# A change to a kernel

A Trainium2 kernel in Tile. Each change is traced through the code before it is run; then its result is given, and at the end why.

## The inputs

From the reference program:

~~~python
D_MODEL = 1024
BATCH = 1
SEQ = 512
DEPTH = 2
HEAD_DIM = 64
A_GROUPS = ((128, 1), (512, 4), (2048, 16))
A_HEADS_PER_GROUP = 4
A_HEADS = A_HEADS_PER_GROUP * len(A_GROUPS)
A_WIDTH = A_HEADS * HEAD_DIM
B_HEADS = D_MODEL // HEAD_DIM
B_WIDTH = B_HEADS * HEAD_DIM
N_A = DEPTH // 2
N_B = DEPTH - N_A
D_FF = 2816
CONV_W = 3
ROPE_DIM = HEAD_DIM // 4
ROPE_THETA = 500000.0
BLK = 128
EPS = 1e-6
NEG = -1e30
kernel_name = "yoco_dilated_fox_convffn_trunk"
_drawn_inputs = setup_inputs
def setup_inputs(seed: int = 0) -> dict:
    key = jax.random.key(seed)
    ks = jax.random.split(key, 14)
    def nrm(k, shape, fan_in):
        return jax.random.normal(k, shape, jnp.float32) * fan_in ** -0.5
    return {
        "x": jax.random.normal(ks[0], (BATCH, SEQ, D_MODEL), jnp.float32),
        "norm_gains": 1.0 + 0.05 * jax.random.normal(ks[1], (DEPTH, 4, D_MODEL), jnp.float32),
        "w_qkv_a": nrm(ks[2], (N_A, D_MODEL, 3 * A_WIDTH), D_MODEL),
        "w_o_a": nrm(ks[3], (N_A, A_WIDTH, D_MODEL), A_WIDTH),
        "w_q_b": nrm(ks[4], (N_B, D_MODEL, B_WIDTH), D_MODEL),
        "w_o_b": nrm(ks[5], (N_B, B_WIDTH, D_MODEL), B_WIDTH),
        "kv_norm": 1.0 + 0.05 * jax.random.normal(ks[6], (D_MODEL,), jnp.float32),
        "w_kvf": nrm(ks[7], (D_MODEL, 2 * B_WIDTH + B_HEADS), D_MODEL),
        "b_f": 3.0 + 0.5 * jax.random.normal(ks[8], (B_HEADS,), jnp.float32),
        "w_up": nrm(ks[9], (DEPTH, D_MODEL, 2 * D_FF), D_MODEL),
        "conv_w": nrm(ks[10], (DEPTH, CONV_W, 2 * D_FF), CONV_W),
        "conv_b": 0.01 * jax.random.normal(ks[11], (DEPTH, 2 * D_FF), jnp.float32),
        "w_down": nrm(ks[12], (DEPTH, D_FF, D_MODEL), D_FF),
    }
def setup_inputs(seed=0):
    import zlib
    import numpy as np
    out = dict(_drawn_inputs(seed))
    spreads = {}
    factors = {'conv_b': 4.734}
    for name, (base, spread) in spreads.items():
        noise = np.random.default_rng([zlib.crc32(name.encode()), seed]).standard_normal(out[name].shape)
        drawn = base * np.exp(spread * noise) if base else spread * noise
        out[name] = __import__('jax').numpy.asarray(drawn.astype(out[name].dtype))
    for name, factor in factors.items():
        out[name] = (out[name] * factor).astype(out[name].dtype)
    return out
~~~

## The kernel

This version passes the check below. Parts that the changes do not touch are left out, as marked.

~~~python
from contextlib import ExitStack
from itertools import chain
import concourse.bass as bass
import concourse.tile as tile
from concourse import mybir
from concourse.masks import make_identity
from concourse._compat import with_exitstack
F32 = mybir.dt.float32
F32R = mybir.dt.float32r
BF16 = mybir.dt.bfloat16
AF = mybir.ActivationFunctionType
ALU = mybir.AluOpType
D = 1024
T = 512
NB = 4
KD = D // 128
HD = 64
DFF = 2816
NF = DFF // 128
# ... lines 20 to 27 stand in the diff
    def __init__(self, nc, new_raw, new_pair, pieces):
        self.nc, self.new_raw, self.new_pair, self.pieces = nc, new_raw, new_pair, pieces
        self.ahead, self.ahead_dma = 4, 2
        self.scales = {}
        self.raw, self.ready, self.half_done = {}, {}, []
        self.n_dma = self.n_split = self.n_get = 0
    def load(self, n):
        while self.n_dma < min(n, len(self.pieces)):
            raw = self.new_raw(self.n_dma)
            for dst, src in self.pieces[self.n_dma](raw):
                self.nc.sync.dma_start(dst, src)
            self.raw[self.n_dma] = raw
            self.n_dma += 1
    def high(self, minus=False):
        if self.n_split < len(self.pieces):
            self.load(self.n_split + 1 + self.ahead_dma)
            raw, pair = self.raw.pop(self.n_split), self.new_pair()
            scales = self.scales.get(self.n_split)
            if scales is None:
                self.nc.scalar.copy(pair[:, 0], raw)
            else:
                for i, g in enumerate(scales):
                    s = slice(i * 1024 // len(scales), (i + 1) * 1024 // len(scales))
                    self.nc.scalar.activation(pair[:, 0, s], raw[:, s], AF.Identity, scale=g)
            self.half_done.append((raw, pair))
            if minus:
                self.minus()
    def minus(self):
        raw, pair = self.half_done[-1]
        self.nc.scalar.activation(pair[:, 1], raw, AF.Copy, scale=-1.0)
    def low(self):
        if self.half_done:
            raw, pair = self.half_done.pop()
            scales = self.scales.get(self.n_split)
            if scales is None:
                self.nc.vector.tensor_tensor(pair[:, 1], raw, pair[:, 0].bitcast(F32), ALU.subtract)
            else:
                for i, g in enumerate(scales):
                    s = slice(i * 1024 // len(scales), (i + 1) * 1024 // len(scales))
                    self.nc.vector.scalar_tensor_tensor(pair[:, 1, s], raw[:, s], g, pair[:, 0, s].bitcast(F32),
                                                        ALU.mult, ALU.subtract)
            self.ready[self.n_split] = (pair[:, 0], pair[:, 1])
            self.n_split += 1
    def take(self, k):
        self.load(self.n_split + k + self.ahead_dma)
        raws = [self.raw.pop(self.n_split + i) for i in range(k)]
        self.n_split += k
        return raws
    def low_added(self):
        if self.half_done:
            raw, pair = self.half_done.pop()
# ... lines 79 to 81 left out
    def high_added(self):
        self.high(True)
        self.low_added()
# ... lines 85 to 88 left out
    def get(self):
        self.n_get += 1
        self.split(self.n_get + self.ahead - 1)
        return self.ready.pop(self.n_get - 1)
@with_exitstack
def trunk_kernel(ctx, tc, x, norm_gains, w_qkv_a, w_o_a, w_q_b, w_o_b, kv_norm, w_kvf, b_f,
                 w_up, conv_w, conv_b, w_down, rope, out):
# ... lines 96 to 99 left out
    p4 = ctx.enter_context(tc.tile_pool(name="p4", bufs=10))
    p2 = ctx.enter_context(tc.tile_pool(name="p2", bufs=8))
    sml = ctx.enter_context(tc.tile_pool(name="sml", bufs=6))
    psp = ctx.enter_context(tc.tile_pool(name="psp", bufs=8, space=bass.MemoryType.PSUM))
    def t8(shape, dt=F32, name="t8"):
        return p8.tile(shape, dt, tag="t8", name=name)
    def t4(shape, dt=F32, name="t4"):
        return p4.tile(shape, dt, tag="t4", name=name)
    def t2(shape, dt=F32, name="t2"):
        return p2.tile(shape, dt, tag="t2", name=name)
    def bank(shape, name="bank"):
        return psp.tile(shape, F32, tag="ps", name=name)
# ... lines 112 to 114 left out
    def cols(w, k0, nk, c0, nc_):
        return w[k0 * 128:(k0 + nk) * 128, c0:c0 + nc_].rearrange("(k p) c -> p k c", p=128)
    wqkv = w_qkv_a[0]
    pieces = []
    def add(f):
        pieces.append(f)
    for g in range(3):
        for s in range(4):
            def f(raw, g=g, s=s):
                v = raw.rearrange("p (k t c) -> p k t c", k=2, t=2)
                src = wqkv.rearrange("(k p) (t c) -> p k t c", p=128, c=256)
                return [(v[:, k], src[:, 2 * s + k, g:g + 4:3, :]) for k in range(2)]
            add(f)
        if g == 0:
            for s in range(2):
                add(lambda raw, s=s: [(raw.rearrange("p (k c) -> p k c", k=4),
                                       cols(wqkv, 4 * s, 4, 1536, 256))])
    for s in range(4):
        add(lambda raw, s=s: [(raw.rearrange("p (k c) -> p k c", k=2), cols(wqkv, 2 * s, 2, 1792, 512))])
    def add_rows(w, chunks):
        for kc in chunks:
# ... lines 136 to 146 stand in the diff
            add(lambda raw, j=j: [(raw, dT[l][j, :, 512:1536])])
        add_rows(w_down[l], range(1, NF, 2))
    add_rows(w_o_a[0], range(6))
    add_ffn(0)
    for hf in range(2):
        for s in range(4):
            add(lambda raw, hf=hf, s=s: [(raw.rearrange("p (k c) -> p k c", k=2),
                                          cols(w_kvf, 2 * s, 2, 1024 + hf * 512, 512))])
            if hf == 1 and s == 0:
                add_cols(w_q_b[0], 0)
        if hf == 0:
            for c in range(8):
                add_cols(w_kvf, c * 128)
    for c in range(1, 8):
        add_cols(w_q_b[0], c * 128)
# ... lines 162 to 164 left out
    def new_raw(n):
        if n >= 6:
            return t4([128, 1024], name="wraw")
        if n % 2 == 0:
            early.append(t8([128, 2, 1024], name="wearly"))
        return early[-1][:, n % 2]
    W = Weights(nc, new_raw, lambda: t8([128, 2, 1024], F32R, name="w"), pieces)
# ... lines 172 to 175 left out
    def load_gain(src, name):
        t = t4([128, D], name=name)
        sp.dma_start(t, bass.AP(tensor=src.tensor, offset=src.offset, ap=[[0, 128], [1, D]]))
        return t
# ... lines 180 to 182 left out
    sp.dma_start(g_row, norm_gains[0, 0].rearrange("(k p) -> k p", p=128))
    zero = t2([128, 512], BF16, name="zero")
    dve.memset(zero, 0.0)
    warm = bank([128, 512], name="warm")
# ... lines 187 to 221 left out
    same = cst.tile([128, 4], F32, name="same")
    def mm3(o, ah, al, bh, bl, first, last, shared=False):
# ... lines 224 to 226 left out
    def rstd_h(b, between=None):
# ... lines 228 to 231 left out
        act.activation(sd, ss, AF.Sqrt, bias=eps_t)
# ... lines 233 to 245 left out
    class Mix:
        def __init__(self, gain):
            self.gain, self.st = gain, {}
# ... lines 249 to 263 left out
        def add(self, b, parts=(slice(0, D),), done=None):
            _, m, sd, _ = self.st.pop(b)
            r = small(1, "rs")
            dve.reciprocal(r, sd)
            for s in parts:
                dve.scalar_tensor_tensor(h[:, b, s], m[:, s], r, h[:, b, s], ALU.mult, ALU.add)
                if done is not None:
                    done(s)
# ... lines 272 to 275 left out
    def transpose_in(b, xn, xT, between=None):
# ... lines 277 to 296 left out
    ALL, LO, HI = slice(0, 512), slice(0, 256), slice(256, 512)
    class Proj:
        def __init__(self, KC, R, get_act):
            self.KC, self.R, self.get_act = KC, R, get_act
            self.w, self.banks, self.done = {}, {}, set()
# ... lines 302 to 317 left out
        def finish(self, bd, ahead, hook=None):
# ... lines 319 to 339 left out
    class Boundary:
        order = (0, 1, 2, 3)
        narrow = False
        def __init__(self, gain_mix, gain_next, name):
            self.mix, self.gain_next, self.name = Mix(gain_mix), gain_next, name
            self.xn, self.r = {}, {}
            self.xT = None
# ... lines 347 to 363 left out
    class SharedBoundary(Boundary):
        order = (2, 3, 0, 1)
        def __init__(self, gain_mix, gains, name):
            super().__init__(gain_mix, None, name)
            self.gains = gains
# ... lines 369 to 410 left out
    class Final:
        order = (2, 3, 0, 1)
        narrow = True
        def __init__(self, gain_mix):
            self.mix = Mix(gain_mix)
        def out(self, b):
            self.mix.add(b, H2, lambda s: sp.dma_start(outv[b * 128:(b + 1) * 128, s], h[:, b, s]))
        def half(self, i, n, hf, o):
            self.mix.half(self.order[i], n, hf, o)
            if n:
                self.out(self.order[i])
        def part(self, b, n, o, c0):
            self.mix.part(b, n, o, slice(c0, c0 + o.shape[-1]), n == 2)
            if n == 2:
                self.out(b)
    def first_products(bd, n):
        bd.norm(3)
        outs = [bank([128, T], name="first") for _ in range(n)]
        ws = []
        for i, o in enumerate(outs):
            ws.append(W.get())
            feat_mm(ws[i], bd.xT, o, LO)
            if i == 0:
                bd.transpose(2)
            if i == 2:
                bd.transpose(3)
        for w, o in zip(ws, outs):
            feat_mm(w, bd.xT, o, HI)
        return outs
    def load_conv(l):
        rows = t2([44, 4, 128], name="cv_rows")
# ... lines 442 to 445 left out
    def conv_columns(rows):
        pc = bank([128, 4, 44], name="cv_ps")
        for j in range(4):
            pe.transpose(pc[:, j, :], rows[:, j, :], ident[:44, :44])
        cp = sml.tile([128, 4, 44], F32, tag="conv", name="conv", bufs=1)
        dve.tensor_copy(cp, pc)
        return cp
    def down_sums(pairs, place, queue, lag, behind):
        live, n = [], len(pairs)
        for i in range(n + lag + behind):
            if i < n:
                l, j = pairs[i]
                a, b = place()
                live.append((a, b))
# ... lines 460 to 463 left out
            if 0 <= i - lag < n:
                a, b = live[i - lag]
                dve.tensor_tensor(a[:, 0:512], a[:, 512:1024], a[:, 0:512], ALU.subtract)
                dve.tensor_tensor(a[:, 512:1024], b[:, 0:512], a[:, 512:1024], ALU.subtract)
                dve.tensor_tensor(b[:, 0:512], b[:, 0:512], a[:, 0:512], ALU.subtract)
                dve.tensor_tensor(b[:, 512:1024], b[:, 512:1024], b[:, 0:512], ALU.subtract)
            i -= lag + behind
            if i >= 0:
                l, j = pairs[i]
                for q, t in enumerate(live[i]):
                    queue.dma_start(dT[l][j, :, q * 1024:q * 1024 + 1024], t)
            yield
    def in_one():
        t = t8([128, 2, 1024], name="dsums")
# ... lines 478 to 513 stand in the diff
            v = [t8([128, 4, T], name=f"xsum{i}") for i in range(2)]
            for i in range(2):
                pool.tensor_tensor(v[i], xT[0][i].bitcast(F32), xT[1][i].bitcast(F32), ALU.add)
            yield
            dve.tensor_tensor(v[0][:, :, LO], v[0][:, :, HI], v[0][:, :, LO], ALU.subtract)
            dve.tensor_tensor(v[0][:, :, HI], v[1][:, :, HI], v[0][:, :, HI], ALU.subtract)
            yield
            dve.tensor_tensor(v[1][:, :, HI], v[1][:, :, HI], v[0][:, :, LO], ALU.subtract)
            dve.tensor_tensor(v[1][:, :, LO], v[1][:, :, LO], v[1][:, :, HI], ALU.subtract)
            yield
            for X, src in ((XA, v[0]), (XB, v[1])):
                X += [t8([128, 4, T], F32R, name="xsh"), t8([128, 4, T], F32R, name="xsl")]
                for k in (0, 2):
# ... lines 527 to 593 stand in the diff
        def pair_load(j):
            if j < ND:
                acts[j] = k = t8([128, 1024], name="dact")
                sp.dma_start(k[:, 0:512], hD[2 * j])
                sp.dma_start(k[:, s2_], hD[2 * j + 1, :, 256:512])
        def pair_sums(j):
            pair_load(j + 1)
            k = acts[j]
            dve.tensor_tensor(k[:, s3_], k[:, a11], k[:, s1_], ALU.subtract)
            dve.tensor_tensor(k[:, s1_], k[:, s1_], k[:, s2_], ALU.add)
            dve.tensor_tensor(k[:, s2_], k[:, s1_], k[:, a11], ALU.subtract)
            pool.dma_start(sD[j], k[:, s2_])
        def pair_highs(j):
            raws[j] = [*W.take(2), acts.pop(j)]
            one[j] = [t8([128, 2, 1024], F32R, name="w") for _ in range(3)]
            for w, r in zip(one[j], raws[j]):
                act.copy(w[:, 0], r)
        def pair_lows(j):
            for w, r in zip(one[j], raws.pop(j)):
                dve.tensor_tensor(w[:, 1], r, w[:, 0].bitcast(F32), ALU.subtract)
        def load_two(j):
            if j < ND:
                later2[j] = k, r4 = t4([128, 768], name="dact2"), t2([128, 512], name="dt4")
# ... lines 617 to 619 left out
        def pair_two(j):
            if j >= ND:
                return
            r1, = W.take(1)
            load_two(j + 1)
            k, r4 = later2.pop(j)
            w, ac = t8([128, 2, 1024], F32R, name="w"), t8([128, 2048], F32R, name="w")
            t4l = t2([128, 512], F32R, name="dt4l")
            act.copy(w[:, 0], r1)
            dve.tensor_tensor(k[:, 0:256], k[:, 256:512], k[:, 0:256], ALU.subtract)
            act.copy(ac[:, 1536:2048], r4)
            act.copy(ac[:, 0:768], k)
            dve.tensor_tensor(w[:, 1], r1, w[:, 0].bitcast(F32), ALU.subtract)
            dve.tensor_tensor(t4l, r4, ac[:, 1536:2048].bitcast(F32), ALU.subtract)
            dve.tensor_tensor(ac[:, 768:1536], k, ac[:, 0:768].bitcast(F32), ALU.subtract)
# ... lines 635 to 637 left out
        def product_of(o, a, q, w, c, bp, first=False):
# ... lines 639 to 662 left out
        def p_1(j, bp):
            p_11(j, bp)
            p_12(j, bp)
        def run(steps):
            for _ in steps:
                pass
        def down(nxt, ahead):
# ... lines 670 to 697 left out
            last = range(ND - LAST, ND)
            for j in range(2, ND - 2):
                for bp in range(2):
                    p_21(j, bp)
                if 2 <= j - 2 < ND - LAST - 2:
                    p_1(j - 2, 0)
                    p_1(j - 2, 1)
                    two.pop(j - 2)
                pair_two(j + 3)
            W.n_get += 3 * ND
            for i, b in enumerate(nxt.order):
                if ahead and i < 3:
                    W.split(W.n_split + 1)
                if b >= 2:
                    nxt.half(i, 0, 1, db[b, 1])
                    for j in range(ND - 2, ND):
                        p_21(j, b - 2)
                    nxt.half(i, 1, 0, db[b, 0])
                    for bp in range(2):
                        p_1(last[0] - 2 + i, bp)
                    if ahead and i == 1:
                        W.split(W.n_split + 1)
                    continue
                narrow = nxt.narrow and i == NB - 1
                for j in last:
                    p_11(j, b, slice(0, 256) if narrow else slice(0, 512))
                if narrow:
                    nxt.part(b, 0, db[b, 0][:, 0:256], 0)
                else:
                    nxt.half(i, 0, 0, db[b, 0])
                for j in last:
                    p_12(j, b)
                if not narrow:
                    nxt.half(i, 1, 1, db[b, 1])
                    continue
                nxt.part(b, 1, db[b, 1], 512)
                for j in last:
                    p_11(j, b, slice(256, 512))
                nxt.part(b, 2, db[b, 0][:, 256:512], 256)
        def half_mm(o, w, x, s, start):
            for k in range(4):
                mm3(o, w[:, 0, k, :], w[:, 1, k, :], x[0][:, k, s], x[1][:, k, s], start and k == 0, k == 3, True)
        def up(w, o, kcs):
            wh, wl = (t.rearrange("p (k c) -> p k c", k=8) for t in w)
            for kc in kcs:
                bh, bl = xs(xT, kc, ALL)
                mm3(o, wh[:, kc, :], wl[:, kc, :], bh, bl, kc == 0, kc == KD - 1)
        base = W.n_get
        first = first_products(bd, 4)
# ... lines 747 to 858 stand in the diff
    st0 = sml.tile([128, 4, 8], F32, tag="st0", name="st0", bufs=1)
    st = sml.tile([128, 3, 4, 8], F32, tag="st", name="st", bufs=1)
    xT = new_xT("xa")
    xP = new_xT("xp")
    rt = sml.tile([128, 2, 4], F32, tag="rt", name="rt", bufs=1)
    rd = tc.dram_tile([T], F32, name="rd")
    def rstd0(b):
        ss, sd = small(1, "s1"), small(1, "sd")
        junk = t2([128, D], BF16, name="junk")
        act.activation(junk, h[:, b, :], AF.Square, scale=1.0 / 32, accum_out=ss)
        act.activation(sd, ss, AF.Sqrt, bias=eps_t)
# ... lines 870 to 877 left out
    def reorder(*blocks):
        for i in range(2):
            for b in blocks:
                for part in range(2):
                    src = by_fourth(xT[part][i][:, :, b * 128:b * 128 + 128])
                    dst = xP[part][i].rearrange("p k (r l) -> p k r l", r=4)[:, :, :, b * 32:b * 32 + 32]
                    pool.tensor_copy(dst, src.bitcast(F32))
    def ax(g, b, kc):
        return xs(xP if g else xT, kc, slice(b * 128, b * 128 + 128))
    qks, qkT, PT, V = {}, {}, {}, {}
    def qk_post(g, b, o):
        if b == 0:
            qks[g] = t8([128, 4, 8, HD], name=f"qk{g}")
        qk = qks[g][:, b]
        act.activation(qk.rearrange("p a d -> p (a d)"), o, AF.Identity, scale=factor(g, b))
        tu = t2([128, 2, 8, 16], name="tu")
# ... lines 894 to 897 left out
        pool.tensor_tensor(tu[:, 0], qk[:, :, 0:16], c2, ALU.mult)
        pool.tensor_tensor(tu[:, 1, :, 0:8], qk[:, :, 8:16], s_lo, ALU.mult)
        pool.tensor_tensor(tu[:, 1, :, 8:16], qk[:, :, 0:8], s_hi, ALU.mult)
# ... lines 901 to 910 left out
    def softmax(g, b, hd, s, mask, p):
        keep = st[:, g, b] if g else st0[:, b]
        dve.tensor_tensor_reduce(p, s, mask, -0.125, BIG, ALU.add, ALU.min, keep[:, hd:hd + 1])
        act.activation(p, p, AF.Exp, bias=keep[:, hd:hd + 1], scale=-1.0, accum_out=keep[:, 4 + hd:5 + hd])
# ... lines 915 to 1008 left out
    def v_proj0(between):
        banks = []
# ... lines 1011 to 1029 left out
    W.ahead = 1
# ... lines 1031 to 1103 left out
    W.ahead = 4
# ... lines 1105 to 1109 left out
    def wide_proj(g, name, post, between):
        banks = [bank([128, T], name=name) for _ in range(4)]
# ... lines 1112 to 1143 left out
    W.ahead = 3
# ... lines 1145 to 1165 left out
    grow = t2([16, 128], name="g_rows")
    sp.dma_start(grow[0:8, :], kv_norm.rearrange("(k p) -> k p", p=128))
    sp.dma_start(grow[8:16, :], norm_gains[1, 0].rearrange("(k p) -> k p", p=128))
    gcol = sml.tile([128, 16], F32, tag="gcol", name="gcol", bufs=1)
    cp = []
    def late():
        combine(2, 0)
        combine(2, 1)
        cp.append(conv_columns(rows))
        pg = bank([128, 16], name="g_ps")
        pe.transpose(pg, grow, ident[:16, :16])
        dve.tensor_copy(gcol, pg)
    bd = Boundary(load_gain(norm_gains[0, 1], "gain01"), load_gain(norm_gains[0, 2], "gain02"), "xb")
    Proj(6, 4, lambda kc: (OT[kc // 2][:, 0, kc % 2, :], OT[kc // 2][:, 1, kc % 2, :])).finish(bd, 4, late)
    wf = t2([128, 8, 16], name="wf")
    sp.dma_start(wf, w_kvf[:, 2048:2064].rearrange("(k p) c -> p k c", p=128))
    wfp = sml.tile([128, 8, 48], F32R, tag="wfp", name="wfp", bufs=1)
    dve.memset(wfp[:, :, 16:32].bitcast(F32), 0.0)
    dve.tensor_copy(wfp[:, :, 0:16], wf)
# ... lines 1185 to 1192 stand in the diff
        return own, slice(64 - 64 * hh, 128 - 64 * hh)
    def keys(c):
        o = bank([128, T], name="k_ps")
        feat_mm(W.get(), bd2.xT, o, ALL)
        if c % 2 == 0:
            kst[c // 2] = t8([128, 4, T], F32R, name=f"kst{c // 2}")
        ts = [kst[(2 * c + hh) // 4][:, (2 * c + hh) % 4, :] for hh in range(2)]
        for hh in range(2):
            own, _ = halves(hh)
            act.copy(ts[hh][own], o[own])
        for hh in range(2):
            own, other = halves(hh)
            dve.tensor_tensor(ts[hh][other], o[own], ts[hh][own].bitcast(F32), ALU.subtract)
    c8 = t2([16, T], name="c8")
    def gates():
        fo = bank([48, T], name="f_ps")
        for kc in range(KD):
            for part in range(2):
                pe.matmul(fo, wfp[:, kc, :], xs(bd2.xT, kc, ALL)[part], start=kc + part == 0,
                          stop=kc + part == KD)
        z = t2([16, T], name="z")
        act.activation(z, fo[0:16], AF.Identity, bias=bfc)
        dve.tensor_tensor(z, fo[32:48], z, ALU.add)
        yield
        u = t2([16, T], name="u")
        e = t2([16, T], name="e")
        dve.tensor_scalar(u, z, -1.0, None, ALU.mult)
        dve.tensor_tensor(u, u, z, ALU.min)
        act.activation(e, u, AF.Exp)
        yield
        dve.tensor_scalar(u, e, 1.0, None, ALU.add)
        dve.scalar_tensor_tensor(e, u, -1.0, e, ALU.add, ALU.subtract)
        dve.tensor_scalar(z, z, 0.0, None, ALU.min)
        lg = t2([16, T], name="lg")
        act.activation(lg, u, AF.Ln)
        dve.reciprocal(u, u)
        yield
        dve.tensor_tensor(e, e, u, ALU.mult)
        dve.tensor_tensor(lg, lg, e, ALU.subtract)
        dve.tensor_tensor(z, z, lg, ALU.subtract)
        dve.memset(u, 1.0)
        yield
        dve.tensor_tensor_scan(c8, u, z, 0.0, ALU.mult, ALU.add)
        dve.tensor_scalar(c8, c8, 8.0, None, ALU.mult)
# ... lines 1237 to 1251 left out
    first, second = bd2.order[:2], bd2.order[2:]
    gate = gates()
    banks = {b: bank([128, 512], name="v_ps") for b in bd2.order}
    wv = []
    W.ahead = 1
# ... lines 1257 to 1290 left out
    def q_high(j):
# ... lines 1292 to 1295 left out
        for hh in range(2):
            own, _ = halves(hh)
# ... lines 1298 to 1328 left out
    banks = [bank([128, 512], name="v_ps") for _ in range(4)]
# ... lines 1330 to 1347 left out
    def f_bias(j, i):
        n = (i + 1) * 128
        bias = t4([128, 2, T], name="bias")
# ... lines 1351 to 1370 left out
    def f_exp(j, i, s):
        n = (i + 1) * 128
        bias = bia.pop((j, i))
# ... lines 1374 to 1389 left out
    def f_transpose(j, i):
        p, _ = prob.pop((j, i))
# ... lines 1392 to 1427 left out
    W.ahead, W.ahead_dma = 1, 1
# ... lines 1429 to 1436 left out
    for n in range(N + 3):
        live = n < N
# ... lines 1439 to 1445 left out
        if live:
# ... lines 1447 to 1454 left out
            if i == 2 and j < 2 or (j, i) >= (6, 2):
                W.low()
# ... lines 1457 to 1459 left out
            if (j, i) in ((7, 1), (7, 2)):
                next(down1)
# ... lines 1462 to 1471 left out
                    f_out_high(ju)
        if live and i == 0:
            q_high(j + 1)
        if live and (i == (j < 2) if j < 6 else (j, i) >= (6, 1) and W.n_split < wo + 4):
            W.high()
    for _ in range(2):
        next(down1)
    f_out_low(7)
    W.ahead, W.ahead_dma = 4, 2
# ... lines 1481 to 1487 stand in the diff
def _rope_table():
    import numpy as np
    inv = np.float32(500000.0) ** (-np.arange(0, 16, 2, dtype=np.float32) / np.float32(16))
    ang = np.arange(T, dtype=np.float32)[:, None] * inv.astype(np.float32)[None, :]
    c, s = np.cos(ang), np.sin(ang)
    t = np.concatenate([c, c, -s, s], axis=1).astype(np.float32)
    n = np.arange(T)
    g1 = n.reshape(128, 4).T.reshape(-1)
    return np.ascontiguousarray(t[np.concatenate([n, g1])].reshape(8, 128, 32).transpose(1, 0, 2))
def kernel(**inputs):
# ... lines 1498 to 1505 left out
    for name, a in vals:
        arrays[f"in_{name}_dram"] = a
        args.append(nc.dram_tensor(f"in_{name}_dram", a.shape, _mybir.dt.from_np(a.dtype), kind="ExternalInput").ap())
    for i, (shape, dtype) in enumerate(_OUTS):
        dt = _mybir.dt.from_np(_np.dtype(dtype))
        args.append(nc.dram_tensor(f"out_{i}_dram", shape, dt, kind="ExternalOutput").ap())
# ... lines 1512 to 1515 left out
~~~

## The check

Each version is built for the chip and then run in the instruction-level simulator with its race detector on. The run must end, and the outputs must be finite and agree with the reference within bounds. A version can fail by a data race, a semaphore race, a deadlock, NaN or inf, wrong values, a read of memory that it has not written, or a refusal by the build. The simulator fills memory that was never written with NaN and refuses most reads of bytes that still belong to an earlier tile. Tile gives a tile its slot at its first write; tiles of one tag take their slots in the order in which the code first writes them, while other ready work may be reordered; a deadlock over slots is found when the kernel is built.

## Change 1, to the kernel above

~~~diff
--- before.py
+++ after.py
@@ -20,8 +20,7 @@
 EPS = 1e-6
 NEG = -1e30
 BIG = 3.0e38
-SEVEN = 4, 5, 7, 8, 10, 11, 13, 14, 16, 17, 19
-ADDED = (6, 9, 12, 15, 18), (18, 20)
+PAIRS = tuple(range(4, 20, 2))
 ND = NF // 2
 LAST = 3
 class Weights:
@@ -136,11 +135,17 @@
             add(lambda raw, kc=kc: [(raw, w[kc * 128:(kc + 1) * 128, :])])
     def add_cols(w, c):
         add(lambda raw, c=c: [(raw.rearrange("p (k c) -> p k c", k=8), cols(w, 0, 8, c, 128))])
+    def add_block(w, q, c):
+        add(lambda raw, q=q, c=c: [(raw.rearrange("p (k c) -> p k c", k=4), cols(w, 4 * q, 4, c, 256))])
     dT = [tc.dram_tile([ND, 128, 2048], F32, name=f"dT{l}") for l in range(2)]
     def add_ffn(l):
         for c in range(NF):
-            add_cols(w_up[l], c * 128)
-            add_cols(w_up[l], DFF + c * 128)
+            if c in PAIRS:
+                for q, f in ((0, 0), (0, DFF), (1, DFF), (1, 0)):
+                    add_block(w_up[l], q, f + c * 128)
+            elif c - 1 not in PAIRS:
+                add_cols(w_up[l], c * 128)
+                add_cols(w_up[l], DFF + c * 128)
         for j in range(ND):
             add(lambda raw, j=j: [(raw[:, 0:512], w_down[l][j * 256:j * 256 + 128, 0:512]),
                                   (raw[:, 512:1024], dT[l][j, :, 0:512])])
@@ -478,36 +483,35 @@
         return t[:, 0], t[:, 1]
     def in_two():
         return [t4([128, 1024], name="dsums") for _ in range(2)]
-    def ffn(l, bd, cp, nxt, ahead):
+    def ffn(l, bd, cp, nxt, gain, ahead):
         hD = tc.dram_tile([NF, 128, T], F32, name="hD")
         sD = tc.dram_tile([ND, 128, 256], F32, name="sD")
         hc = {}
-        def taps(c, banks, between=None):
-            bb = t4([128, 2, T], name="bb")
-            for s, ch in ((0, c), (1, NF + c)):
-                ps = banks[s]
-                act.activation(bb[:, s, :], ps, AF.Identity, bias=cp[:, 3, ch:ch + 1], scale=cp[:, 2, ch:ch + 1])
-                dve.scalar_tensor_tensor(bb[:, s, 1:], ps[:, :T - 1], cp[:, 1, ch:ch + 1], bb[:, s, 1:],
-                                         ALU.mult, ALU.add)
-                dve.scalar_tensor_tensor(bb[:, s, 2:], ps[:, :T - 2], cp[:, 0, ch:ch + 1], bb[:, s, 2:],
-                                         ALU.mult, ALU.add)
-                if s == 0 and between is not None:
-                    between()
-            return bb
-        gated = []
-        def product():
-            if gated:
-                c, bb = gated.pop()
+        def tap(bb, c, s, ps):
+            ch = c + s * NF
+            act.activation(bb[:, s, :], ps, AF.Identity, bias=cp[:, 3, ch:ch + 1], scale=cp[:, 2, ch:ch + 1])
+            dve.scalar_tensor_tensor(bb[:, s, 1:], ps[:, :T - 1], cp[:, 1, ch:ch + 1], bb[:, s, 1:], ALU.mult, ALU.add)
+            dve.scalar_tensor_tensor(bb[:, s, 2:], ps[:, :T - 2], cp[:, 0, ch:ch + 1], bb[:, s, 2:], ALU.mult, ALU.add)
+        class Chunk:
+            def __init__(self, c, banks):
+                self.c, self.banks = c, banks
+            def tap(self, s):
+                if s == 0:
+                    self.bb = t4([128, 2, T], name="bb")
+                tap(self.bb, self.c, s, self.banks[s])
+            def taps(self):
+                self.tap(0)
+                self.tap(1)
+                self.gelu()
+            def gelu(self):
+                act.activation(self.bb[:, 0, :], self.bb[:, 0, :], AF.Gelu_apprx_tanh)
+            def product(self):
+                c = self.c
                 if c - 1 in hc:
                     pool.dma_start(hD[c - 1], hc.pop(c - 1))
                 hc[c] = t2([128, T], name="hc")
-                dve.tensor_tensor(hc[c], bb[:, 0, :], bb[:, 1, :], ALU.mult)
-        def glu(c, bb):
-            act.activation(bb[:, 0, :], bb[:, 0, :], AF.Gelu_apprx_tanh)
-            gated.append((c, bb))
-        def post(c, banks, between=None):
-            product()
-            glu(c, taps(c, banks, between))
+                dve.tensor_tensor(hc[c], self.bb[:, 0, :], self.bb[:, 1, :], ALU.mult)
+                del self.bb
         xT = None
         XA, XB = [], []
         def sums_in():
@@ -527,67 +531,83 @@
                     act.copy(X[0][:, k:k + 2], src[:, k:k + 2])
                     dve.tensor_tensor(X[1][:, k:k + 2], src[:, k:k + 2], X[0][:, k:k + 2].bitcast(F32), ALU.subtract)
                     yield
-        halves, rest, late = {}, {}, []
-        def split_pair(pair, src, n=1024):
-            act.copy(pair[:, 0, :n], src)
-            yield
-            dve.tensor_tensor(pair[:, 1, :n], src, pair[:, 0, :n].bitcast(F32), ALU.subtract)
-        def add_low(w, raw):
-            act.activation(w[:, 1], raw, AF.Copy, scale=-1.0)
-            pool.dma_start(w[:, 1], raw, accum_op=ALU.add)
-        def sub_low(w, raw, n=1024):
-            dve.tensor_tensor(w[:, 1, :n], raw, w[:, 0, :n].bitcast(F32), ALU.subtract)
-        def weights_a(c):
-            if c >= NF:
-                return
-            if c not in SEVEN:
-                for i in range(2):
-                    if c in ADDED[i]:
-                        W.high_added()
-                    else:
-                        W.high()
-                        W.low()
-                    yield
-                return
-            r0, r1 = W.take(2)
-            w = [t8([128, 2, 1024], F32R, name="w") for _ in range(2)]
-            sa, sb = (t4([128, 1024], name="wsum") for _ in range(2))
-            a11, a12, a21, a22 = r0[:, 0:512], r0[:, 512:1024], r1[:, 0:512], r1[:, 512:1024]
-            act.copy(w[0][:, 0], r0)
-            if c - 1 not in SEVEN:
-                add_low(w[0], r0)
-            dve.tensor_tensor(sa[:, 0:512], a11, a21, ALU.subtract)
-            dve.tensor_tensor(sb[:, 0:512], a21, a22, ALU.add)
-            yield
-            dve.tensor_tensor(sa[:, 512:1024], sb[:, 0:512], a11, ALU.subtract)
-            if c - 1 not in SEVEN:
-                act.copy(w[1][:, 0], sa)
-                add_low(w[1], sa)
-            v = [t.rearrange("p s (q k c) -> p s q k c", q=2, k=4) for t in w]
-            halves[c] = dict(A11=v[0][:, :, 0], A12=v[0][:, :, 1], S3=v[1][:, :, 0], S2=v[1][:, :, 1])
-            rest[c] = w, r0, a12, a22, sa, sb
-        def weights_b(c):
-            if c not in rest:
-                return
-            (w0, w1), r0, a12, a22, sa, sb = rest.pop(c)
-            if c - 1 in SEVEN:
-                act.copy(w1[:, 0], sa)
-                sub_low(w0, r0)
-            w = [t8([128, 2, 1024], F32R, name="w") for _ in range(2)]
-            dve.tensor_tensor(sb[:, 512:1024], a12, sa[:, 512:1024], ALU.subtract)
-            act.copy(w[1][:, 0, 0:512], a22)
-            if c - 1 in SEVEN:
-                sub_low(w1, sa)
-            yield
-            act.copy(w[0][:, 0], sb)
-            if c - 1 in SEVEN:
-                late.append(lambda: sub_low(w[0], sb))
-            else:
-                add_low(w[0], sb)
-            sub_low(w[1], a22, 512)
-            v = [t.rearrange("p s (q k c) -> p s q k c", q=2, k=4) for t in w]
-            halves[c].update(S1=v[0][:, :, 0], S4=v[0][:, :, 1], A22=v[1][:, :, 0])
-            yield
+        def X(i):
+            return xT[0][i], xT[1][i]
+        class Pair:
+            def __init__(self, c):
+                self.c, self.t, self.f = c, {}, {}
+            def take(self, *keys):
+                self.f.update(zip(keys, W.take(len(keys))))
+            def add(self, key, a, b, op, out=None):
+                f = self.f
+                f[key] = out if out is not None else t4([128, 1024], name="wsum")
+                dve.tensor_tensor(f[key], f[a], f[b], op)
+            def s1(self):
+                self.add("S1", "A21", "A22", ALU.add)
+            def s3(self):
+                self.add("S3", "A11", "A21", ALU.subtract, self.f["A21"])
+            def s2(self):
+                self.add("S2", "S1", "A11", ALU.subtract)
+            def s4(self):
+                self.add("S4", "A12", "S2", ALU.subtract)
+            def high(self, key, added=False):
+                self.t[key] = w = t8([128, 2, 1024], F32R, name="w")
+                act.copy(w[:, 0], self.f[key])
+                if added:
+                    pool.tensor_scalar(w[:, 1], w[:, 0].bitcast(F32), -1.0, 1.0, ALU.mult, ALU.mult)
+                    pool.dma_start(w[:, 1], self.f[key], accum_op=ALU.add)
+            def low(self, key):
+                w = self.t[key]
+                dve.tensor_tensor(w[:, 1], self.f[key], w[:, 0].bitcast(F32), ALU.subtract)
+            def prod(self, key, outs, x, s, start=False):
+                w = self.t.pop(key).rearrange("p s (k c) -> p s k c", k=4)
+                for i, o in enumerate(outs):
+                    half_mm(o, w[:, :, :, i * 128:i * 128 + 128], x, s, start)
+            def new_banks(self):
+                return [bank([128, T], name="up") for _ in range(2)]
+            def at(self, banks, s):
+                return [o[:, s] for o in banks]
+            def keep(self, banks, s):
+                t = t2([128, 2, 256], name="csum")
+                for i, o in enumerate(banks):
+                    act.copy(t[:, i], o[:, s])
+                return t
+            def p_1(self):
+                self.G = self.new_banks()
+                self.prod("A11", self.at(self.G, HI), X(0), LO, True)
+            def keep_1(self):
+                self.k1 = self.keep(self.G, HI)
+            def p_7(self):
+                self.V = self.new_banks()
+                self.prod("S3", self.at(self.V, LO), XA, HI, True)
+            def keep_7(self):
+                self.k7 = self.keep(self.V, LO)
+            def p_6(self):
+                self.prod("S2", self.at(self.G, HI), XB, HI)
+            def keep_2(self):
+                self.k2 = self.keep(self.G, HI)
+            def p_4(self):
+                self.prod("A22", self.at(self.V, LO), XB, LO)
+            def p_5(self):
+                self.prod("S1", self.at(self.G, HI), XA, LO)
+            def p_2(self):
+                self.prod("A12", self.at(self.G, LO), X(1), LO)
+            def p_3(self):
+                self.prod("S4", self.at(self.G, HI), X(1), HI)
+            def sum_3(self):
+                for i, v in enumerate(self.V):
+                    dve.tensor_tensor(v[:, LO], v[:, LO], self.k2[:, i], ALU.add)
+                del self.k2
+            def sum_4(self):
+                for i, (g, v) in enumerate(zip(self.G, self.V)):
+                    dve.tensor_tensor(v[:, HI], g[:, HI], self.k7[:, i], ALU.add)
+                del self.k7
+            def sum_1(self):
+                for i, g in enumerate(self.G):
+                    dve.tensor_tensor(g[:, LO], g[:, LO], self.k1[:, i], ALU.add)
+                del self.k1
+            def chunks(self):
+                return [Chunk(self.c + i, (self.G[i], self.V[i])) for i in range(2)]
         acts, one, two, raws, later2 = {}, {}, {}, {}, {}
         H = slice(0, 512), slice(512, 1024)
         a11, s1_, s3_, s2_ = (slice(i * 256, i * 256 + 256) for i in range(4))
@@ -747,112 +767,155 @@
         xT = bd.xT
         extra = sums_in()
         next(extra)
-        post(0, first[0:2])
+        done, last = Chunk(0, first[0:2]), Chunk(1, first[2:4])
+        done.taps()
         next(extra)
-        post(1, first[2:4])
-        W.ahead = 1
+        done.product()
+        last.taps()
+        W.ahead, W.ahead_dma = 1, 3
         W.split(base + 7)
         W.high_added()
-        steps = iter(())
-        begun = None
-        before = None
-        for c in range(2, NF):
-            if c == NF - 4:
+        pairs = [Pair(c) for c in PAIRS]
+        p, n = pairs[0:2]
+        banks = p.new_banks()
+        up(W.get(), banks[0], range(KD))
+        for _ in range(3):
+            next(extra, None)
+        p.take("A11", "A21", "A22")
+        p.high("A11", True)
+        p.s1()
+        p.s3()
+        up(W.get(), banks[1], range(KD))
+        run(extra)
+        p.high("S1", True)
+        done, last = last, Chunk(2, banks)
+        banks = p.new_banks()
+        up(W.get(), banks[0], range(KD))
+        done.product()
+        last.tap(0)
+        p.high("S3")
+        p.s2()
+        last.tap(1)
+        p.high("S2")
+        last.gelu()
+        p.take("A12")
+        p.low("S3")
+        p.s4()
+        up(W.get(), banks[1], range(KD))
+        p.high("A22", True)
+        p.low("S2")
+        last.product()
+        n.take("A11")
+        n.high("A11", True)
+        p.p_1()
+        p.keep_1()
+        prev, m = None, [Chunk(3, banks)]
+        for i, p in enumerate(pairs):
+            W.n_get += 4
+            n, n2 = (pairs[i + k] if i + k < len(pairs) else None for k in (1, 2))
+            a, b = m[0], m[-1]
+            p.p_7()
+            if prev:
+                prev.sum_1()
+            a.tap(0)
+            p.high("A12", True)
+            p.keep_7()
+            p.p_6()
+            a.tap(1)
+            if n:
+                n.take("A21", "A22")
+                n.s1()
+            else:
+                W.high_added()
+            p.high("S4")
+            p.keep_2()
+            p.p_4()
+            a.gelu()
+            if prev:
+                b.tap(0)
+            a.product()
+            p.low("S4")
+            p.p_5()
+            p.sum_3()
+            if n:
+                n.s3()
+            if prev:
+                b.tap(1)
+            if n:
+                n.high("A22", True)
+                n.p_1()
+            else:
+                W.high_added()
+                begun = W.get(), bank([128, T], name="up")
+                up(*begun, range(4))
+            p.sum_4()
+            if n:
+                n.high("S3")
+            if prev:
+                b.gelu()
+            if n:
+                n.high("S1", True)
+            p.p_2()
+            if n:
+                n.s2()
+            if prev:
+                b.product()
+            if n:
+                n.take("A12")
+                n.s4()
+                n.keep_1()
+            else:
+                W.high_added()
                 pair_load(0)
-            steps = chain(steps, weights_b(c + 1), weights_a(c + 2))
-            if c + 2 == SEVEN[0]:
-                steps = chain(steps, weights_b(c + 2))
-            if c in SEVEN:
-                w = halves.pop(c)
-                W.n_get += 2
-                x11, x21, x22 = [(xT[0][i], xT[1][i], s) for i, s in ((0, LO), (1, LO), (1, HI))]
-                if begun:
-                    banks, s1, s17 = begun
-                else:
-                    banks = [bank([128, T], name="up") for _ in range(2)]
-                    s1, s17 = (t2([128, 256], name="csum") for _ in range(2))
-                s12 = t2([128, 256], name="csum")
-                o1, o2, o3, o4 = banks[0][:, LO], banks[0][:, HI], banks[1][:, LO], banks[1][:, HI]
-                def prod(o, a, x, start=False, w=w):
-                    half_mm(o, w[a], x[0:2], x[2], start)
-                def begin():
-                    act.copy(s1, o1)
-                    prod(o3, "S3", (*XA, HI), True)
-                    dve.tensor_tensor(s17, o3, s1, ALU.add)
-                    prod(o2, "S2", (*XB, HI))
-                def join():
-                    dve.tensor_tensor(s12, o2, s1, ALU.add)
-                if begun:
-                    prod(o2, "S2", (*XB, HI))
-                    product()
-                    join()
-                    bb = taps(*before)
-                else:
-                    prod(o1, "A11", x11, True)
-                    product()
-                    bb = taps(*before, begin)
-                    join()
-                prod(o3, "A22", (*XB, LO))
-                prod(o1, "A12", x21)
-                prod(o2, "S1", (*XA, LO))
-                next(steps, None)
-                glu(before[0], bb)
-                next(steps, None)
-                if c + 1 in SEVEN:
-                    next(steps, None)
-                dve.tensor_tensor(o4, o2, s17, ALU.add)
-                if c + 1 in SEVEN:
-                    begun = ([bank([128, T], name="up") for _ in range(2)],
-                             *(t2([128, 256], name="csum") for _ in range(2)))
-                    b1, b3 = (o[:, LO] for o in begun[0])
-                    prod(b1, "A11", x11, True, halves[c + 1])
-                    act.copy(begun[1], b1)
-                    prod(b3, "S3", (*XA, HI), True, halves[c + 1])
-                else:
-                    begun = W.get(), bank([128, T], name="up")
-                    up(*begun, range(4))
-                prod(o2, "S4", x22)
-                if c + 1 not in SEVEN:
-                    next(steps, None)
-                dve.tensor_tensor(o3, o3, s12, ALU.add)
-                if c + 1 in SEVEN:
-                    late.pop()()
-                    dve.tensor_tensor(begun[2], b3, begun[1], ALU.add)
-                else:
-                    next(steps, None)
-                dve.tensor_tensor(o2, o2, s1, ALU.add)
-            else:
-                banks = [bank([128, T], name="up") for _ in range(1 if begun else 2)]
-                if begun:
-                    w, first = begun
-                    banks = [first, *banks]
-                for s in range(2):
-                    if s == 0 and begun:
-                        up(*begun, range(4, KD))
-                        begun = None
-                    else:
-                        up(W.get(), banks[s], range(KD))
-                    if s == 0 and before:
-                        product()
-                        bb = taps(*before, (lambda: pair_lows(0)) if c == NF - 1 else None)
-                        next(steps, None)
-                        glu(before[0], bb)
-                        if c >= NF - 2:
-                            pair_highs(c - NF + 2)
-                            pair_sums(c - NF + 3)
-                    next(steps, None)
-                    for _ in range(3):
-                        next(extra, None)
-            if c + 1 not in SEVEN or c + 2 in SEVEN:
-                run(steps)
-            before = c, banks
-            if c == NF - 3:
-                pair_sums(0)
-        post(*before, lambda: pair_lows(1))
+            p.p_3()
+            if n:
+                n.high("S2")
+            if n2:
+                n2.take("A11")
+                n2.high("A11", True)
+            if n:
+                n.low("S3")
+                n.low("S2")
+            prev, m = p, p.chunks()
+        W.ahead_dma = 2
+        W.high_added()
+        nxt.mix.gain = load_gain(gain, f"gain{l}3")
+        pair_sums(0)
+        a, b = m
+        banks = [begun[1], bank([128, T], name="up")]
+        up(*begun, range(4, KD))
+        prev.sum_1()
+        a.tap(0)
+        a.tap(1)
+        a.gelu()
+        b.tap(0)
+        a.product()
+        up(W.get(), banks[1], range(KD))
+        b.tap(1)
+        b.gelu()
+        pair_highs(0)
+        pair_sums(1)
+        last = Chunk(NF - 2, banks)
+        banks = prev.new_banks()
+        up(W.get(), banks[0], range(KD))
+        b.product()
+        last.tap(0)
+        pair_lows(0)
+        last.tap(1)
+        last.gelu()
+        pair_highs(1)
+        pair_sums(2)
+        up(W.get(), banks[1], range(KD))
+        last.product()
+        last = Chunk(NF - 1, banks)
+        last.tap(0)
+        pair_lows(1)
+        last.tap(1)
+        last.gelu()
         pair_highs(2)
         pair_sums(3)
         pair_lows(2)
-        product()
+        last.product()
         pool.dma_start(hD[NF - 1], hc.pop(NF - 1))
         down(nxt, ahead)
         W.ahead = 4
@@ -1185,8 +1248,8 @@
     dve.tensor_tensor(wfp[:, :, 32:48], wf, wfp[:, :, 0:16].bitcast(F32), ALU.subtract)
     bfc = sml.tile([16, 1], F32, tag="bfc", name="bfc", bufs=1)
     sp.dma_start(bfc, b_f.rearrange("(p o) -> p o", o=1))
-    bd2 = SharedBoundary(load_gain(norm_gains[0, 3], "gain03"), gcol, "xk")
-    ffn(0, bd, cp[0], bd2, 4)
+    bd2 = SharedBoundary(None, gcol, "xk")
+    ffn(0, bd, cp[0], bd2, norm_gains[0, 3], 4)
     kst = {}
     def halves(hh):
         own = slice(64 * hh, 64 * hh + 64)
@@ -1481,7 +1544,7 @@
     cp = conv_columns(load_conv(1))
     bd = Boundary(load_gain(norm_gains[1, 1], "gain11"), load_gain(norm_gains[1, 2], "gain12"), "xc")
     po.finish(bd, 4)
-    ffn(1, bd, cp, Final(load_gain(norm_gains[1, 3], "gain13")), 0)
+    ffn(1, bd, cp, Final(None), norm_gains[1, 3], 0)
 _INS = ["x", "norm_gains", "w_qkv_a", "w_o_a", "w_q_b", "w_o_b", "kv_norm", "w_kvf", "b_f",
         "w_up", "conv_w", "conv_b", "w_down"]
 _OUTS = [((1, 512, 1024), "float32")]
~~~

### Trace

1. Diff hunks in order.
 - Constants: `SEVEN`/`ADDED` become `PAIRS` = 4,6,...,18.
 - Pieces: `add_block` loads a 512x256 weight block (`p (k c)`, k=4), four per pair. Chunks 0-3, 20 and 21 keep `add_cols`.
 - `ffn` gains `gain`. `tap`, `Chunk` replace `taps/glu/post` (tags t4 `bb`, t2 `hc`).
 - `Pair` replaces `weights_a/b` (t8 `w`, t4 `wsum`, t2 `csum`, PSUM `up`).
 - The main loop is rewritten, with `W.ahead_dma` 3 and then 2.
 - The last gain of each layer, `norm_gains[l, 3]`, is loaded late, through `nxt.mix.gain`. Both callers pass None.

2. Piece count. Old: 22*2 = 44 pieces. New: 4*2 + 8*4 + 2*2 = 44. Odd c from 5 to 19 hits neither branch, since c-1 is in `PAIRS`. Later indices keep their numbers.

3. Do gets and takes stay in step (relative to base)? `first_products` gets 4 with ahead 4, so n_split = 7; `W.high_added()` makes it 8. Four gets for chunks 2 and 3 bring n_get to 8, and `split(n_get)` never exceeds 8, so no block piece is split by mistake. The takes are A11,A21,A22 (8,9,10), A12 (11), next A11 (12); in the loop A21,A22 (13,14), A12 (15), A11 (16), and so on. In the last trip n_split = 40 = n_get; four `high_added` give 44 and the four gets use 41..44. `pair_highs(0)` then takes pieces 44 and 45, its own rows. The counts agree.

4. Which block is which? The order (0,0),(0,DFF),(1,DFF),(1,0) gives A11 = gate K-low, A21 = value K-low, A22 = value K-high, A12 = gate K-high. Gate = A11 X0 + A12 X1; value = A21 X0 + A22 X1. `sums_in` leaves XA LO = B12-B11 (T1), XA HI = B22-B12 (T3), XB HI = B22-T1 (T2), XB LO = B21-T2 (-T4).

5. Algebra. G HI = P1, saved as k1; V LO = P7, saved as k7; G HI += P6 gives U2, saved as k2; V LO += A22(-T4); G HI += P5. `sum_3`: V LO = P7-P4+U2, the value LO. `sum_4`: V HI = U2+P5+P7, the value HI, issued before `p_3`. `p_2` then `sum_1`: G LO = P2+P1. `p_3`: G HI = U2+P5+P3. All four are Winograd's results. S3 = A11-A21, S2 = S1-A11 and S4 = A12-S2 match.

6. Written bits. `p_1` starts on HI of each G bank. The Trainium skill's PSUM page says a first matmul clears the bits of the whole 2 KiB bank. `p_2` into LO, with no start, therefore overwrites stale data; `p_6`, `p_5`, `p_3` into HI accumulate. V starts on LO, and V HI is wholly written by DVE before a tap reads it. Each add has one PSUM operand as input, so the two-PSUM-input limit is kept.

7. Could a product read an unready weight? S3 and S2 have high and low before `p_7` and `p_6`; A22 and S1 are added in the previous trip; A12 is added before `p_2`; S4's low precedes `p_5` and so `p_3`. `s3` overwrites A21 in place, after `s1` read it and with exactly equal addresses. `s2` and `s4` come before their sources are dropped. No gap.

8. `pool.tensor_scalar(w[:, 1], w[:, 0]..., -1.0, 1.0, mult, mult)` reads and writes SBUF only, legal for GpSimd by memory. It writes -high, already rounded. The accumulating DMA follows on the same bytes; Tile orders it. Value: raw - high, as in the removed `add_low`.

9. t4 slots, 10. First pair: at `S2`, bb, raws 8..13, S1, S2 = 9. Trip i=1: after `take` raws 16..21; plus S1, S4, bb a, bb b at `b.tap(0)` = 10. That is exactly full. The removal of an early gain tile keeps an eleventh away. Next allocation is S2, after `a.product`, `low("S4")` and the added A22 free three: 8. Last trip: A12, 40..43, S4, bb = at most 7; tail with the gain, raws 44..47 and two bb = 7. Fits.

10. t8 slots; the pool's bufs line is left out. xT 4 + XA/XB 4 + weights: at `n.high("A11")` before `p.p_1()` the pair holds A11,S1,S3,S2,A22 and n's A11, total 14. In steady trips 5 or 6 weights, 13 or 14. Tail at `pair_sums(2)`: xT 4, one ready weight, six pair weights, three `dact` = 14. The old tail at the same call held the same set, so a count of 14 fitted already.

11. t2, 8 slots: k1, k7, k2 and at most two `hc` = 5, with `k1` of the next pair only after k7 and k2 are consumed. Ample.

12. PSUM, 8 banks. At `p_7`: the previous pair's 4, own G 2, new V 2 = 8. Does the next `p_1` need a ninth? `a` and `b` are both tapped on both sides before `n.p_1()`, and none of those taps depends on it, so 6 result. Last trip: 4 + `begun` = 5. Tail: m's 4 + 2, then `b.tap(1)` precedes `new_banks`' first write. No cycle.

13. Product order: chunks 0,1,2,3, then (4,5)...(18,19),20,21, so every `hc.pop(c - 1)` finds its tile and hD[21] is stored at the end. `pair_load(j)` reads rows 2j and 2j+1, stored long before.

14. Names: inside `Chunk.tap`, the call `tap(...)` resolves to the function in `ffn`, not to the method. `X` in `sums_in` is local there. `half_mm`, `up` and `run` are bound before the first call. The removed `split_pair` and `post` show no printed use left; parts of `down` are not printed. `nxt.mix.gain` is set before `down(nxt, ahead)`, where the printed lines first use `nxt`.

15. Weighing. No printed line yields a race, a cycle or a wrong term. The riskiest new access is the second `bb` in steady trips, filling the tenth t4 slot; `a.product()` and `p.low("S4")`, which need nothing later, close it. The second is V HI over a bank with another live half, whose last product, `p_4`, is issued before `sum_4`. Remaining risk sits in the unprinted t8 count and the accuracy of more Winograd chunks. The forecast is a pass.

Verdict before the run: it passes the check (chance of passing: 84 in 100).

### Result

The version passed the check. It also gave the right result on a Trainium2 chip.

## Why change 1 passed

A near version deadlocked:

~~~text
DeadlockException: Deadlock detected!
Tile bb_2795 (needed by I-2796, InstActivation from kernel.py::492) is waiting for a slot of tag 't4' of pool 'p4' (bufs=10); all of that tag's slots are held by bb_2721, gain03_1976, wraw_2521, wraw_2523, wraw_2652, wraw_2685, wraw_2759, wraw_2761, wsum_2654, wsum_2763.
If the tiles on a line above must be live at the same time, raise bufs= for their tag or give some of them another tag.
  line 1574, in kernel: with _tile.TileContext(nc) as tc:
~~~

From that version to this one:

~~~diff
--- before.py
+++ after.py
@@ -484,5 +484,5 @@
     def in_two():
         return [t4([128, 1024], name="dsums") for _ in range(2)]
-    def ffn(l, bd, cp, nxt, ahead):
+    def ffn(l, bd, cp, nxt, gain, ahead):
         hD = tc.dram_tile([NF, 128, T], F32, name="hD")
         sD = tc.dram_tile([ND, 128, 256], F32, name="sD")
@@ -880,4 +880,5 @@
         W.ahead_dma = 2
         W.high_added()
+        nxt.mix.gain = load_gain(gain, f"gain{l}3")
         pair_sums(0)
         a, b = m
@@ -1248,6 +1249,6 @@
     bfc = sml.tile([16, 1], F32, tag="bfc", name="bfc", bufs=1)
     sp.dma_start(bfc, b_f.rearrange("(p o) -> p o", o=1))
-    bd2 = SharedBoundary(load_gain(norm_gains[0, 3], "gain03"), gcol, "xk")
-    ffn(0, bd, cp[0], bd2, 4)
+    bd2 = SharedBoundary(None, gcol, "xk")
+    ffn(0, bd, cp[0], bd2, norm_gains[0, 3], 4)
     kst = {}
     def halves(hh):
@@ -1544,5 +1545,5 @@
     bd = Boundary(load_gain(norm_gains[1, 1], "gain11"), load_gain(norm_gains[1, 2], "gain12"), "xc")
     po.finish(bd, 4)
-    ffn(1, bd, cp, Final(load_gain(norm_gains[1, 3], "gain13")), 0)
+    ffn(1, bd, cp, Final(None), norm_gains[1, 3], 0)
 _INS = ["x", "norm_gains", "w_qkv_a", "w_o_a", "w_q_b", "w_o_b", "kv_norm", "w_kvf", "b_f",
         "w_up", "conv_w", "conv_b", "w_down"]
~~~

The t4 pool has `bufs=10`, and the version needs all ten at `b.tap(0)` in a steady trip. With `W.ahead_dma` at 3, `n.take("A21", "A22")` leaves six raws live: n's A11, A21, A22 and three prefetched. p's S4, n's S1, `a`'s bb and `b`'s new bb make 6 + 2 + 2 = 10.

The near version's message lists the same set: six `wraw`, two `wsum`, `bb_2721`, and `gain03_1976`, with `bb_2795` waiting as an eleventh. That gain was loaded at `SharedBoundary(load_gain(...))` before `ffn`, so it occupied a slot through every trip, though its first use comes in `down`. This version passes None and runs `nxt.mix.gain = load_gain(gain, f"gain{l}3")` after the last trip. There the raws have thinned out: gain, raws 44 to 47 and two bb make at most 7.

Deciding rule, from the message and the settled behaviour of Tile: tiles of one tag that must be live together cannot outnumber `bufs`. Why the scheduler freed neither `bb_2721` nor S4 first is not shown; likely because `a.product()` and `p.low("S4")` are written after `b.tap(0)`.

The trace in hindsight. Step 9 decided it: the count of 10 and "The removal of an early gain tile keeps an eleventh away" match the near version's holders exactly.

Step 15 is false where it says of the tenth slot that "`a.product()` and `p.low("S4")`, which need nothing later, close it". The near version has both lines and still deadlocked with `bb_2721` and a `wsum` held; the late gain load closes it.

Step 10 rested on left-out lines: p8's size and the tiles of `new_xT` are not printed. The run settles that doubt, and the open one on accuracy; the chip run agrees.

To carry over. When a rewrite adds temporaries to a shared tag, count at the fullest trip the prefetched tiles and also every long-lived tile of that tag loaded earlier by the caller, such as a gain not used until later; do not count on a release written after the waiting tile's first write.
